# A change to a kernel

A Trainium2 kernel in Tile. Each change is traced through the code before it is run; then its result is given, and at the end why.

## The inputs

From the reference program:

~~~python
D_MODEL = 1024
BATCH = 1
SEQ = 256
DEPTH = 2
GRID_W = 64
CTX_LEN = 256
HEAD_DIM = 64
ROPE_BASE = 10000.0
EPS = 1e-6
NA_HEADS = 8
NA_WIN_ROWS = 8
NA_WIN_COLS = 16
NA_QCOLS = 16
NA_KCOLS = 32
NA_WIDTH = NA_HEADS * HEAD_DIM
SSM_HEADS = 16
SSM_HEADDIM = 64
SSM_D_INNER = SSM_HEADS * SSM_HEADDIM
SSM_STATE = 128
SSM_GROUPS = 2
SSM_CONV = 5
SSM_CONV_CH = SSM_D_INNER + 2 * SSM_GROUPS * SSM_STATE
SCAN_CHUNK = 128
SWA_HEADS = 8
SWA_KV_HEADS = 2
SWA_WINDOW = 128
SWA_BLOCK = 128
SWA_Q = SWA_HEADS * HEAD_DIM
SWA_KV = SWA_KV_HEADS * HEAD_DIM
RET_HEADS = 8
RET_QK_DIM = 64
RET_V_DIM = 128
RET_QK = RET_HEADS * RET_QK_DIM
RET_V = RET_HEADS * RET_V_DIM
EVEN_IN = 3 * NA_WIDTH + SSM_D_INNER + SSM_CONV_CH + 2 * SSM_HEADS
EVEN_OUT = NA_WIDTH + SSM_D_INNER
ODD_IN = SWA_Q + 2 * SWA_KV + 2 * RET_QK + 2 * RET_V
ODD_OUT = SWA_Q + RET_V
D_FF = 2816
N_EXPERTS = 8
TOP_K = 2
D_FF_EXPERT = 3584
kernel_name = "hybrid_diffusion_prefix_backbone"
~~~

The reference program's inputs, by name, type and shape:

~~~text
x: float32 [1, 256, 1024]
c: float32 [1, 1024]
ctx: float32 [1, 256, 1024]
c_ctx: float32 [1024]
ada_w: float32 [2, 1024, 6144]
ada_b: float32 [2, 6144]
norm_attn_g: float32 [2, 1024]
norm_ffn_g: float32 [2, 1024]
ev_w_in: float32 [1, 1024, 4128]
ev_w_out: float32 [1, 1536, 1024]
na_rpb: float32 [1, 8, 15, 31]
ssm_conv_w: float32 [1, 5, 1, 1536]
ssm_conv_b: float32 [1, 1536]
ssm_dt_bias: float32 [1, 2, 16]
ssm_a_log: float32 [1, 2, 16]
ssm_d: float32 [1, 16]
ssm_norm_g: float32 [1, 1024]
ffn_w1: float32 [1, 1024, 2816]
ffn_w3: float32 [1, 1024, 2816]
ffn_w2: float32 [1, 2816, 1024]
od_w_in: float32 [1, 1024, 3840]
od_w_out: float32 [1, 1536, 1024]
swa_sink: float32 [1, 8]
ret_log_decay: float32 [1, 2, 8]
ret_gn_g: float32 [1, 1024]
ret_gn_b: float32 [1, 1024]
moe_router: float32 [1, 1024, 8]
moe_w1: float32 [1, 8, 1024, 3584]
moe_w3: float32 [1, 8, 1024, 3584]
moe_w2: float32 [1, 8, 3584, 1024]
final_g: float32 [1024]
~~~

## The kernel

This version passes the check below. Parts that the changes do not touch are left out, as marked.

~~~python
import math
from contextlib import ExitStack
import numpy as np
import concourse.bass as bass
import concourse.tile as tile
from concourse import mybir
from concourse._compat import with_exitstack
F32 = mybir.dt.float32
F32R = mybir.dt.float32r
I32 = mybir.dt.int32
AF = mybir.ActivationFunctionType
ALU = mybir.AluOpType
AX = mybir.AxisListType
PSUM = bass.MemoryType.PSUM
P = 128
# ... lines 16 to 22 left out
def _const_tables():
# ... lines 24 to 37 left out
    groups = {
        "ca": [("ident", p == r), ("ones", np.ones((P, P))), ("ult", p < r)],
        "ct": [("tle", p <= r), ("tge", p >= r), ("ugt", p > r)],
# ... lines 41 to 79 left out
    A["xt"] = xt.reshape(KD, P, 512).transpose(1, 0, 2)
    cc = np.zeros((P, KD, 32), np.float32)
    cc[:, :, 0] = _cols(c_ctx)
    cc[:, :, 1] = _cols(c[0])
    cc[:, 0, 16] = 1.0
    A["cc"] = cc
    aw = ada_w.reshape(2, KD, P, 3, 2, 2, 512)
    A["ada"] = aw[0].transpose(2, 0, 4, 1, 3, 5).reshape(3, KD, 2, P, 1024)[:2]
    A["ad4"] = aw[0, :, :, 2, 0].reshape(KD, P, 1024)
    ac = aw.reshape(2, 4, 2, P, 3, 2, 2, 512).transpose(0, 4, 6, 5, 1, 3, 2, 7).reshape(2, 3, 4, 4, P, 1024)
    A["adc"] = cat([ac[0, 2, 1::2], ac[1].reshape(12, 4, P, 1024)])
    vec = [_cols(ada_b[0]), _cols(ada_b[1]),
           _cols(norm_attn_g[0]), _cols(norm_attn_g[1]), _cols(norm_ffn_g[0]), _cols(norm_ffn_g[1]),
           _cols(final_g), _cols(ssm_norm_g[0]),
           _cols(ret_gn_g[0]), _cols(ret_gn_b[0]), _cols(ssm_conv_b[0]),
           ssm_conv_w[0, :, 0, :].reshape(5, 12, P).transpose(2, 1, 0).reshape(P, 60),
           _cols(cat([ssm_dt_bias[0].reshape(-1), np.zeros(96, np.float32)]))]
    ld = ret_log_decay[0]
    vec += [np.repeat(ld.reshape(2, 4, 2).transpose(2, 0, 1), 64, axis=0).reshape(P, 8)]
    A["vec"] = cat(vec, axis=1)
    rows = [ssm_a_log[0].reshape(-1), ssm_d[0], swa_sink[0], ld.reshape(-1)]
    A["row"] = cat(rows)[None, :]
    w = ev_w_in[0]
    q, k, v, z, xbc, dt = np.split(w, np.cumsum([512, 512, 512, 1024, 1536])[:].tolist(), axis=1)
    dtp = cat([dt, np.zeros((D, 96), np.float32)], axis=1)
    bx = _blocks(cat([q, k, dtp, xbc, z], axis=1))
    bx[:48] = bx[:48].reshape(3, 2, 2, 4, P, P).transpose(2, 0, 1, 3, 4, 5).reshape(48, P, P)
    A["evx"] = _tiles(bx)
    A["evv"] = v.reshape(4, 2, P, 512).transpose(0, 2, 1, 3).reshape(4, P, 1024)
    for i in range(3):
        A["evo%d" % i] = _tiles(_blocks(ev_w_out[0, 512 * i:512 * i + 512]))
    f = cat([ffn_w1[0].reshape(D, NF, 1, P), ffn_w3[0].reshape(D, NF, 1, P)], axis=2).reshape(D, 2 * NF * P)
    A["f13"] = _tiles(_blocks(f))
    A["f2"] = _tiles(_blocks(ffn_w2[0]))
    w = od_w_in[0]
    q, k, v, rq, rk, rv, rg = np.split(w, np.cumsum([512, 128, 128, 512, 512, 1024])[:].tolist(), axis=1)
    q = q.reshape(D, 2, 4, 64).transpose(0, 2, 1, 3).reshape(D, 512)
    A["odx"] = _tiles(_blocks(cat([k, rk[:, :2 * P], q, v, rk[:, 2 * P:], rq, rg], axis=1)))
    ov = rv.reshape(2, 4, P, 4, 256).transpose(3, 0, 2, 1, 4).reshape(8, P, 1024)
    A["odv"] = ov
    wo = od_w_out[0]
    wq = wo[:512].reshape(2, 4, 64, D).transpose(1, 0, 2, 3).reshape(512, D)
    A["ods"] = _tiles(_blocks(wq))
    A["odr"] = _tiles(_blocks(wo[512:]))
    q0 = np.arange(256)
    kc = np.arange(64)
    qr, qc = q0 // 64, q0 % 64
    c0 = np.clip(qc - 8, 0, 48)
    ok = (kc[None, :] >= c0[:, None]) & (kc[None, :] < c0[:, None] + 16)
    ci = np.clip(kc[None, :] - qc[:, None] + 15, 0, 30)
    dr = np.arange(4)[None, :] - qr[:, None] + 7
    b = na_rpb[0][:, dr[:, :, None], ci[:, None, :]]
    b = np.where(ok[None, :, None, :], b, np.float32(NEG))
    A["nab"] = b.reshape(8, 2, P, 256).transpose(0, 2, 1, 3).reshape(8, P, 512)
    A["rt"] = moe_router[0].reshape(KD, P, NE).transpose(1, 0, 2)
    m13 = cat([moe_w1[0].reshape(NE, 1, 2, 4, P, 7, 512), moe_w3[0].reshape(NE, 1, 2, 4, P, 7, 512)], axis=1)
    A["m13"] = m13.transpose(0, 5, 1, 2, 4, 3, 6).reshape(NE, 7, 4, P, 2048)
    m2 = moe_w2[0].reshape(NE, 7, 2, 2, P, 1024)
    A["m2"] = m2.transpose(0, 1, 2, 4, 3, 5).reshape(NE, 7, 2, P, 2048)
    return {k: np.ascontiguousarray(v, dtype=np.float32) for k, v in A.items()}
VOFF = {}
_o = 0
for _n, _w in (("adab0", 48), ("adab1", 48), ("ga0", 8), ("ga1", 8), ("gf0", 8), ("gf1", 8), ("fin", 8),
               ("sng", 8), ("rgg", 8), ("rgb", 8), ("cvb", 12), ("cvw", 60), ("dtb", 1), ("ldp", 8)):
    VOFF[_n] = (_o, _w)
    _o += _w
@with_exitstack
def tile_backbone(ctx: ExitStack, tc: tile.TileContext, A, out, upto=99, dbg=None):
    nc = tc.nc
    V, S, T, G = nc.vector, nc.scalar, nc.tensor, nc.gpsimd
    NPG, NHP, NW, NA = 22, 4, 3, 2
    GN0 = 5
# ... lines 152 to 158 stand in the diff
    FT = (0,) + (2, 1, 1) * 6 + (3, 3, 3)
    NSPC = 4
    PRO = (1, 3, 5, 7)
    ONG = ((0, 0), (0, 1))
    cp = ctx.enter_context(tc.tile_pool(name="cp", bufs=1))
    c1_guard = tc.tile_pool(name="c1", bufs=1)
    c1 = c1_guard.__enter__()
    ps_guard = tc.tile_pool(name="ps", bufs=1, space=PSUM)
    ps = [ps_guard.__enter__()]
    dr = ctx.enter_context(tc.tile_pool(name="dr", bufs=1, space=bass.MemoryType.DRAM))
    wp_guard = tc.tile_pool(name="wp", bufs=1)
    wp = wp_guard.__enter__()
    NB = {"mm": 2, "ax": 2, "pt": 2, "po": 1, "ada": 1}
    turn = []
    def bank(tag="mm"):
        if turn and tag == "ax":
            turn.append(turn.pop(0))
            tag = turn[0]
        return ps[0].tile([P, 512], F32, tag=tag, name="bk_" + tag, bufs=NB[tag])
    ca = cp.tile([P, A["ca"].shape[1]], F32, name="ca")
    vec = cp.tile([P, A["vec"].shape[1]], F32, name="vec")
    ct = c1.tile([P, A["ct"].shape[1]], F32, tag="ct", name="ct")
    row = c1.tile([P, A["row"].shape[1]], F32, name="row")
    scc = c1.tile([P, KD, 32], F32, tag="scc", name="scc")
    xT = cp.tile([P, KD, 512], F32, name="xT")
    mhalf = cp.tile([P, 16], F32, name="mhalf")
    rtw = cp.tile([P, KD, NE], F32, name="rtw")
    shr = cp.tile([P, NE], F32, name="shr")
    rst1 = cp.tile([P, 2], F32, name="rst1")
    rtp = cp.tile([P, 64], F32, name="rtp")
    logits = cp.tile([P, 16], F32, name="logits")
    G.memset(mhalf, -0.5)
    nc.sync.dma_start(scc, A["cc"])
    for i in range(2):
        nc.sync.dma_start(xT[:, 4 * i:4 * i + 4, :], A["xt"][:, 4 * i:4 * i + 4, :])
    nc.sync.dma_start(ca, A["ca"])
    nc.sync.dma_start(vec, A["vec"])
    held = {"ca": ca, "ct": ct}
    def C(n):
        g, o, w = _CW[n]
        return held[g][:, o:o + w]
    def vc(n):
        o, w = VOFF[n]
        return vec[:, o:o + w]
    ident, ones = C("ident"), C("ones")
    def dump(name, ap):
        if dbg is not None and name in dbg:
            nc.gpsimd.dma_start(dbg[name], ap)
    pool, pages = [None], [None]
    def hp(shape, name, dt=F32):
        return pool[0].tile(shape, dt, tag="hp", name=name, bufs=NHP)
    def pm_(shape):
        return pool[0].tile(shape, F32, tag="Pm", name="Pm", bufs=2)
    def sm_(shape, name):
        t = pool[0].tile([P, 32], F32, tag="sm", name=name, bufs=8)
        n = int(np.prod(shape))
        v = t[:, :n]
        if len(shape) == 2:
            v = v.rearrange("p (a b) -> p a b", a=shape[0])
        return v
    def pg(shape, name, dt=F32, tag="pg"):
        if tag == "pg":
            return pages[0].tile(shape, dt, tag=tag, name=name, bufs=NPG)
        return pool[0].tile(shape, dt, tag=tag, name=name, bufs={"pz": 8, "nab": 2}[tag])
    class Act:
        def __init__(self, n, name, dt=F32, nz=0):
            n = (n + 1) // 2
            self.pg = [pg([P, 2, 512], name, dt, "pz" if i >= n - nz else "pg") for i in range(n)]
        def __call__(self, k, a=0, b=512):
            return self.pg[k // 2][:, k % 2, a:b]
    def araw_tile(tag="araw"):
        return wp.tile([P, 1024], F32, tag=tag, name="araw", bufs=NA if tag == "araw" else NW)
    def split(hi, lo, src):
        a = S.activation(hi, src, AF.Copy)
        v = V.tensor_tensor(lo, src, hi.bitcast(F32), op=ALU.subtract)
# ... lines 234 to 254 left out
    def mm3(o, wh, wl, xh, xl, first, last):
        T.matmul(o, wh, xh, start=first, stop=False)
        T.matmul(o, wh, xl, start=False, stop=False)
        T.matmul(o, wl, xh, start=False, stop=last)
# ... lines 259 to 261 left out
    def ada_load(l, g, k, half, tag="araw"):
        raw = pg([P, 1024], "araw", F32, tag) if tag[0] == "p" else araw_tile(tag)
# ... lines 264 to 271 left out
    def ada_evac(pa, l, g, halves):
        n = 64 * len(halves)
        sb = hp([P, 512], "adas") if l and g else pool[0].tile([P, 512], F32, tag="nab", name="adas", bufs=2)
# ... lines 275 to 314 left out
    def ada_evac2(pa, l, parts):
        n = 32 * len(parts)
        sb = hp([P, 512], "adas")
# ... lines 318 to 395 left out
    def rstd(pst, n, scale, r=None):
        r = sm_([n], "rstd") if r is None else r
        V.tensor_scalar(r, pst, scale, EPS, op0=ALU.mult, op1=ALU.add)
        G.tensor_tensor(r, r, mhalf[:, :n], op=ALU.pow)
        return r
    def diag(r, n, dg=None):
        dg = hp([P, 4, P], "dg") if dg is None else dg
        V.tensor_tensor(dg[:, :n, :], ident[:, None, :].to_broadcast([P, n, P]),
                        r[:, :, None].to_broadcast([P, n, P]), op=ALU.mult)
        return dg[:, :n, :]
    def diag_bcast(o, r, n):
        T.matmul(o, ones, diag(r, n), start=True, stop=True)
    sqs = {}
    def norm_sq(s, k, fresh=True, hold=False):
# ... lines 410 to 413 left out
        else:
            sq = hp([P, 256], "sq")
# ... lines 416 to 430 left out
    def norm_apply(l, w, s, k, pb, hf):
        sh = 0 if w == 0 else 3
        r = slice(s * 256, s * 256 + 256)
        t = hp([P, 256], "nt")
        V.tensor_tensor(t, xT[:, k, r], pb, op=ALU.mult)
        if k % 2:
            S.activation(hf, t, AF.Identity, scale=gs[:, l, w, s, k:k + 1], bias=mcol(l, s, sh, k))
        else:
            V.tensor_scalar(hf, t, gs[:, l, w, s, k:k + 1], mcol(l, s, sh, k), op0=ALU.mult, op1=ALU.add)
    def norm_k(l, w, s, k, pb, hH, hL):
        hf = hp([P, 256], "nh")
# ... lines 442 to 453 left out
    def proj_mm(ws, m, K, xh, xl, pp, a, b, k0=0, k1=None, n=None):
        k1 = K if k1 is None else k1
        for k in range(k0, k1):
            wh, wl = ws.block(m * K + k)
            mm3(pp[:, a:b], wh, wl, xh(k, a, b), xl(k, a, b), k == 0, k == K - 1)
    def layer0():
# ... lines 460 to 464 left out
        for s in range(2):
            pbs.append(bp[:, s * 256:s * 256 + 256])
# ... lines 467 to 471 left out
        def evac_q(m, pp):
            if m < 4:
                S.activation(qH(m), pp, AF.Copy, scale=0.125)
                V.scalar_tensor_tensor(qL(m), pp, 0.125, qH(m).bitcast(F32), op0=ALU.mult, op1=ALU.subtract)
# ... lines 476 to 485 left out
        xn = [pg([P, 2, 512], "xn") for _ in range(4)]
        raws = [[ada_load(0, 0, k, 0, "pg") for k in range(KD)], []]
        ws.block(0)
        for k in range(KD):
            raws[1].append(ada_load(0, 0, k, 1, "pz"))
# ... lines 491 to 494 left out
        def first_norm(half):
# ... lines 496 to 502 left out
            for k in range(4 * half, 4 * half + 4):
                hf = pool[0].tile([P, 512], F32, tag="nab", name="hf", bufs=2)
                for s in range(2):
                    r = slice(s * 256, s * 256 + 256)
                    sc, sh = gs[:, 0, 0, s, k:k + 1], mcol(0, s, 0, k)
                    if s:
                        S.activation(hf[:, r], xn[k // 2][:, k % 2, r], AF.Identity, scale=sc, bias=sh)
# ... lines 510 to 550 left out
        def scores(os, t, q0, k0, k1):
            q, k = (q0, q0 + P), (k0, k1)
            for i, (a, b) in enumerate(((qH, kH), (qH, kL), (qL, kH))):
                for hh, o in enumerate(os):
                    rr = slice(hh * 64, hh * 64 + 64)
                    T.matmul(o, a(t, *q)[rr], b(t, *k)[rr], start=i == 0, stop=i == 2)
        def nattn():
            for t in range(4):
                po = bank("po")
                ptcs = []
                bias = [pool[0].tile([P, 2, 256], F32, tag="nab", name="nab", bufs=2) for _ in range(2)]
                for hh in range(2):
                    nc.sync.dma_start(bias[hh], A["nab"][2 * t + hh].rearrange("p (q k) -> p q k", q=2))
                for qt in range(2):
                    scs = [bank("ax") for _ in range(2)]
                    scores(scs, t, 256 + qt * P, 0, 512)
                    for hh, sc in enumerate(scs):
                        V.tensor_tensor(sc[:, 256:], sc[:, 256:], bias[hh][:, qt, :], op=ALU.add)
                        sm = sm_([4], "sm")
                        V.tensor_reduce(sm[:, 0:1], sc, axis=AX.X, op=ALU.max, negate=True)
                        Pm = pm_([P, 512])
                        S.activation(Pm, sc, AF.Exp, bias=sm[:, 0:1], accum_out=sm[:, 1:2])
                        V.reciprocal(sm[:, 2:3], sm[:, 1:2])
                        V.tensor_scalar(Pm, Pm, sm[:, 2:3], None, op0=ALU.mult)
                        pt = bank("pt")
                        for kt in range(4):
                            T.transpose(pt[:, kt * P:(kt + 1) * P], Pm[:, kt * P:(kt + 1) * P], ident)
                        S.copy(pts[hh][:, :, qt * P:(qt + 1) * P], pt.rearrange("p (t k) -> p t k", t=4))
                    yield
                scs = [bank("ax") for _ in range(2)]
                for qt in range(2):
                    scores([sc[:, qt * 256:qt * 256 + 256] for sc in scs], t, qt * P, 0, 256)
                for sc in scs:
                    sm = sm_([3, 2], "smc")
                    V.tensor_reduce(sm[:, 0, :], sc.rearrange("p (q k) -> p q k", q=2), axis=AX.X, op=ALU.max,
                                    negate=True)
                    Pm = pm_([P, 2, 256])
                    for qt in range(2):
                        S.activation(Pm[:, qt, :], sc[:, qt * 256:qt * 256 + 256], AF.Exp, bias=sm[:, 0, qt:qt + 1],
                                     accum_out=sm[:, 1, qt:qt + 1])
                    V.reciprocal(sm[:, 2, :], sm[:, 1, :])
                    V.tensor_tensor(Pm, Pm, sm[:, 2, :, None].to_broadcast([P, 2, 256]), op=ALU.mult)
                    pt = bank("pt")
                    for qt in range(2):
                        for kt in range(2):
                            T.transpose(pt[:, (kt * 2 + qt) * P:(kt * 2 + qt + 1) * P],
                                        Pm[:, qt, kt * P:(kt + 1) * P], ident)
                    PTc = hp([P, 2, 256], "PTc")
                    S.copy(PTc, pt.rearrange("p (k q) -> p k q", k=2))
                    ptcs.append(PTc)
                for c0, n, src in ((256, 4, pts), (0, 2, ptcs)):
                    for kt in range(n):
                        for i in range(2):
                            T.matmul(po[i * 64:i * 64 + 64, c0:c0 + 256],
                                     vt[:, kt, (2 * t + i) * 64:(2 * t + i) * 64 + 64], src[i][:, kt, :],
                                     start=kt == 0, stop=kt == n - 1)
                yield
                split(nH(t), nL(t), po)
        na_it = nattn()
        pp = proj(8)
        dtT = hp([P, 512], "dtT")
        S.activation(dtT, pp, AF.Identity, bias=vc("dtb"))
        pt = bank("pt")
        for c in range(4):
            T.transpose(pt[:, c * P:(c + 1) * P], dtT[:, c * P:(c + 1) * P], ident)
        dtp = pg([P, 8, 4, 32], "dtp")
        x, u, w1, ln, rc, dt, av, wd = [dtp[:, i] for i in range(8)]
        na = c1.tile([P, 32], F32, name="na")
        V.tensor_copy(x, pt.rearrange("p (c k) -> p c k", c=4)[:, :, 0:32])
        S.activation(u, x, AF.Abs)
        S.activation(u, u, AF.Exp, scale=-1.0)
        S.activation(na, row[:, 0:32], AF.Exp)
        V.tensor_scalar(w1, u, 1.0, None, op0=ALU.add)
        S.activation(ln, w1, AF.Ln)
        V.reciprocal(rc, w1)
        V.tensor_scalar(w1, w1, 1.0, None, op0=ALU.subtract)
        V.tensor_tensor(u, u, w1, op=ALU.subtract)
        V.tensor_tensor(u, u, rc, op=ALU.mult)
        V.tensor_tensor(ln, ln, u, op=ALU.add)
        V.scalar_tensor_tensor(dt, x, 0.0, ln, op0=ALU.max, op1=ALU.add)
        V.scalar_tensor_tensor(av, dt, -1.0, na[:, None, :].to_broadcast([P, 4, 32]), op0=ALU.mult, op1=ALU.mult)
        pst = bank("ax")
        psv = pst[:, :384].rearrange("p (c k) -> p c k", c=4)
        for o, w, a, b in ((0, "tle", 0, 16), (16, "tge", 16, 32), (32, "ugt", 0, 16), (48, "ult", 16, 32),
                           (64, "ones", 0, 32)):
            T.matmul(psv[:, :, o:o + b - a], C(w), av[:, :, a:b], start=True, stop=True)
        ex = c1.tile([P, 4, 96], F32, name="ex")
        S.activation(ex, psv, AF.Exp)
# ... lines 639 to 647 stand in the diff
                T.matmul(pac[32 * i:32 * i + 32, c * P:(c + 1) * P], av[:, c, :], C("tge" if i % 2 else "tle"),
                         start=True, stop=True, tile_position=(0, 32 * i))
        acs = pg([P, 2, 512], "acs")[0:64, 0]
        S.activation(acs, pac[0:64, :], AF.Copy)
        acd = dr.tile([64, 512], F32, name="acd")
        nc.sync.dma_start(acd, acs)
        cacc = Act(12, "cacc")
        cvw, cvb = vc("cvw"), vc("cvb")
        for i, m in enumerate((8, 9, 10, 11, 0, 1, 2, 3, 4, 5, 6, 7)):
            pp = proj(9 + m)
            xp = pp.rearrange("p (s t) -> p s t", s=2)
            acc = cacc(m).rearrange("p (s t) -> p s t", s=2)
            S.activation(acc, xp, AF.Copy, scale=cvw[:, m * 5 + 2:m * 5 + 3])
            for d in (-2, -1, 1, 2):
                a0, a1, b0 = max(0, -d), 256 - max(0, d), max(0, d)
                V.scalar_tensor_tensor(acc[:, :, a0:a1], xp[:, :, b0:b0 + a1 - a0],
                                       cvw[:, m * 5 + d + 2:m * 5 + d + 3], acc[:, :, a0:a1],
                                       op0=ALU.mult, op1=ALU.add)
            if i >= 1:
                next(na_it, None)
        for _ in na_it:
            pass
        for i in range(2):
            nc.sync.dma_start(xT[:, 4 * i:4 * i + 4, :], A["xt"][:, 4 * i:4 * i + 4, :])
        xtok = [pg([P, 1024], "xtok") for _ in range(4)]
        BT = pg([P, 2, 512], "BT")
        CT = pg([P, 2, 512], "CT")
        Btok = pg([P, 4, 2, P], "Btok")
        z = Act(8, "z", F32, 4)
        def hb(ap):
            return ap[:, :, None].to_broadcast([P, ap.shape[1], 64])
        def hv(ap):
            return ap.rearrange("p (h d) -> p h d", d=64)
        def conv_tail(m):
            if m >= 10:
                S.activation(CT[:, m - 10, :], cacc(m), AF.Silu, bias=cvb[:, m:m + 1])
                return
            dst = BT[:, m - 8, :] if m >= 8 else cacc(m)
            S.activation(dst, cacc(m), AF.Silu, bias=cvb[:, m:m + 1])
            pt = bank("pt")
            for c in range(4):
                T.transpose(pt[:, c * P:(c + 1) * P], dst[:, c * P:(c + 1) * P], ident)
            for c in range(4):
                d2 = Btok[:, c, m - 8, :] if m >= 8 else xtok[c][:, m * P:(m + 1) * P]
                if c % 2:
                    S.activation(d2, pt[:, c * P:(c + 1) * P], AF.Copy)
                else:
                    V.tensor_copy(d2, pt[:, c * P:(c + 1) * P])
        def state(c, d, Hprev):
            H = pg([P, 1024], "H")
            if Hprev is not None:
                V.tensor_tensor(hv(H), hv(Hprev), hb(ex[:, c, 64 + d * 16:64 + d * 16 + 16]), op=ALU.mult)
            for g in range(2):
                r = slice(g * 512, g * 512 + 512)
                wx = hp([P, 512], "wx")
                o = d * 16 + g * 8
                V.tensor_tensor(hv(wx), hv(xtok[c][:, r]), hb(wd[:, c, o:o + 8]), op=ALU.mult)
                pt = bank("ax")
                T.matmul(pt, Btok[:, c, g, :], wx, start=True, stop=True)
                if Hprev is None:
                    S.copy(H[:, r], pt)
                else:
                    V.tensor_tensor(H[:, r], H[:, r], pt, op=ALU.add)
            return H
        yo = []
        def yoff(c, d, H):
            for g in range(2):
                r = slice(g * 512, g * 512 + 512)
                pt = bank("ax")
                T.matmul(pt, CT[:, g, c * P:(c + 1) * P], H[:, r], start=True, stop=True)
                tmp = hp([P, 512], "yt")
                V.tensor_tensor(hv(tmp), hv(pt), hb(ex[:, c, d * 16 + g * 8:d * 16 + g * 8 + 8]), op=ALU.mult)
                V.tensor_tensor(yo[c][:, r], yo[c][:, r], tmp, op=ALU.add)
        def ssm1():
            for m in (8, 9, 10, 11, 0, 1, 2, 3, 4, 5, 6, 7):
                conv_tail(m)
                if m % 2:
                    yield
            for c in range(4):
                yo.append(pg([P, 1024], "yo"))
                G.tensor_tensor(hv(yo[c]), hv(xtok[c]), hb(row[:, 32:48]), op=ALU.mult)
            for d, seq in ((1, (1, 0, 3, 2)), (0, (0, 1, 2, 3))):
                H = None
                for n in range(3):
                    H = state(seq[n], d, H)
                    yoff(seq[n + 1], d, H)
                    yield
        ya = []
        psq, bks = [], []
        def gsum(g, parts):
            bks.append(bank("po"))
            for t in range(4):
                for i, sq in enumerate(parts):
                    T.matmul(bks[g][:, t:t + 1], sq[:, t * P:(t + 1) * P], ones[:, 0:1],
                             start=i == 0, stop=i == len(parts) - 1)
        def gdiag(g):
            return diag(rstd(bks[g][:, 0:4], 4, 1.0 / 512), 4)
        def gnorm(g, dg):
            yH, yL = Act(4, "yH", F32R), Act(4, "yL", F32R)
            ya.append((yH, yL))
            pb = bank("ax")
            T.matmul(pb, ones, dg, start=True, stop=True)
            for i in range(4):
                m = g * 4 + i
# ... lines 752 to 767 stand in the diff
                if n < 16:
                    sel = n % 2 * 48 + n // 2 * 2
                    nc.sync.dma_start(Eb[n % 5].rearrange("p a b c -> p (a b c)"),
                                      acd[sel:sel + 2].rearrange("a b -> (a b)").partition_broadcast(P))
            for n in range(3):
                bcast(n)
            for pr in range(8):
# ... lines 775 to 807 stand in the diff
                V.tensor_tensor(z(pr), z(pr), py, op=ALU.mult)
                if pr == 4:
                    gsum(0, psq)
                    psq.clear()
                sq = pm_([P, 512])
                S.activation(sq, z(pr), AF.Square)
                if psq and pr < 7:
                    G.tensor_tensor(psq[0], psq[0], sq, op=ALU.add)
                else:
                    psq.append(sq)
                yield
                if pr == 4:
                    dg = gdiag(0)
                if pr == GN0:
                    gnorm(0, dg)
            gsum(1, psq)
            gnorm(1, gdiag(1))
        s1 = ssm1()
        for m in range(8):
            pp = proj(21 + m)
            S.activation(z(m), pp, AF.Silu)
            next(s1, None)
            next(s1, None)
        for _ in s1:
            pass
        dump("xtok0", xtok[0])
        need(0, 1)
        def out_proj(i, wo, m):
            pp = bank()
            proj_mm(wo, m, 4, *(ya[0] if i else (nH, nL)), pp, 0, 512)
            for _ in range(TKO):
                tick()
            for s in range(2):
                resid(0, 2, m, pp[:, s * 256:s * 256 + 256], s)
        todo = [(i, wo, m) for i in range(2) for wo in [Stream(A["evo%d" % i])] for m in range(8)]
        for i, _ in enumerate(ssm2()):
            for _ in range(TKS if i < 8 else 0):
                tick()
            if todo[0][0] == 0 or ya:
                out_proj(*todo.pop(0))
        dump("ys", z.pg[0])
        for t in todo:
            out_proj(*t)
        wo = Stream(A["evo2"])
        for m in range(2):
            pp = bank()
            proj_mm(wo, m, 4, *ya[1], pp, 0, 512)
            for s in range(2):
                resid(0, 2, m, pp[:, s * 256:s * 256 + 256], s, True)
        need(0, 2)
        fH, fL = Act(8, "fH", F32R), Act(8, "fL", F32R)
        for s in range(2):
            for m in range(2, 8):
                pp = bank()
                proj_mm(wo, m, 4, *ya[1], pp, s * 256, s * 256 + 256)
                resid(0, 2, m, pp[:, s * 256:s * 256 + 256], s, True)
            norm(0, 1, s, fH, fL)
        dump("x1", xT)
        return fH, fL
    def ffn0(hH, hL):
        ws = Stream(A["f13"])
        gH, gL = Act(NF, "gH", F32R, 4), Act(NF, "gL", F32R, 4)
        pre = [bank(), bank(), bank("ax")]
        for s in range(2):
            for i in range(3):
                proj_mm(ws, i, 8, hH, hL, pre[i], s * 256, s * 256 + 256)
        for f in range(NF):
            if f:
                with tc.issue_after(gate[1]):
                    for _ in range(FT[f]):
                        next(bg1, None)
            pp = []
            for i in range(2):
                if pre:
                    pp.append(pre.pop(0))
                    continue
                pp.append(bank())
                proj_mm(ws, 2 * f + i, 8, hH, hL, pp[i], 0, 512)
            sl = hp([P, 512], "fsl")
# ... lines 887 to 908 left out
    def layer1(hH, hL):
        nc.sync.dma_start(rtw, A["rt"])
        for g in ("cA", "cB", "cC"):
            held[g] = pg([P, A[g].shape[1]], g)
            nc.sync.dma_start(held[g], A[g])
        cos, sin = C("cos"), C("sin")
        ws = Stream(A["odx"])
        def rope(dst, src):
            pt = bank("ax")
            T.matmul(pt[:, 0:256], C("perm"), src, start=True, stop=True)
            t1 = hp([P, 2, 256], "rp")
            G.tensor_tensor(t1[:, 0], src, cos, op=ALU.mult)
            V.tensor_tensor(t1[:, 1], pt[:, 0:256], sin, op=ALU.mult)
            V.tensor_tensor(dst, t1[:, 0], t1[:, 1], op=ALU.add)
        lt = pg([P, 8, 64], "lt", F32, "nab")
        def lgam(dst, src, n):
            e, w1, ln, rc = [lt[:, i, :n] for i in range(4)]
            S.activation(e, src, AF.Exp)
            V.tensor_scalar(w1, e, -1.0, 1.0, op0=ALU.mult, op1=ALU.add)
            S.activation(ln, w1, AF.Ln)
            V.reciprocal(rc, w1)
            V.scalar_tensor_tensor(w1, w1, 1.0, e, op0=ALU.subtract, op1=ALU.add)
            V.tensor_tensor(w1, w1, rc, op=ALU.mult)
            V.tensor_tensor(dst, ln, w1, op=ALU.subtract)
# ... lines 933 to 937 left out
        for d in range(2):
            for jt in range(2):
                S.activation(jd[:, d, jt, :], lg[:, d * 8:d * 8 + 8], AF.Exp,
                             scale=C("jb" if d else "jf")[:, jt:jt + 1])
        kT = pm_([P, 512])
        kHL = pg([P, 2, 512], "k1s", F32R)
        kH, kL = kHL[:, 0], kHL[:, 1]
        rkT = Act(4, "rk")
        rqT = pg([P, 4, 256], "rq")
        qH, qL = pg([P, 4, 256], "q1H", F32R, "pz"), pg([P, 4, 256], "q1L", F32R, "pz")
        def evac_rk(m, pp):
            S.activation(rkT(m), pp, AF.Copy, scale=0.125)
# ... lines 950 to 963 left out
        for m in range(4):
            pp = proj(3 + m, 256)
            q = hp([P, 2, 256], "qtmp")
            S.activation(q[:, 0], pp[:, 256:], AF.Copy, scale=0.125)
            rope(q[:, 1], q[:, 0])
            split(qH[:, m, :], qL[:, m, :], q[:, 1])
        v1 = pg([P, 4, P], "v1", F32, "nab")
        rv = [pg([P, 1024], "rv") for _ in range(4)]
        vT = hp([P, 512], "vT")
# ... lines 973 to 977 left out
        def vproj(n):
            pv = [bank() for _ in range(2)]
            for k in range(KD):
# ... lines 981 to 983 left out
                for t in range(4):
                    r = (t * P, (t + 1) * P)
                    o = pv[t // 2][:, t % 2 * 256:t % 2 * 256 + 256]
                    for i, (x, y) in enumerate(((hH, wh), (hH, wl), (hL, wh))):
                        T.matmul(o, x(k, *r), y[:, cs], start=k == 0 and i == 0 and t % 2 == 0,
                                 stop=k == 7 and i == 2, skip_group_check=True)
            for t in range(4):
                S.activation(rv[t][:, n * 256:n * 256 + 256], pv[t // 2][:, t % 2 * 256:t % 2 * 256 + 256], AF.Copy)
        sH, sL = pg([P, 4, 256], "sH", F32R, "pz"), pg([P, 4, 256], "sL", F32R, "pz")
        def swa():
            for t in range(4):
                po = bank("po")
                PTs = [pg([P, 4, 256], "PT", F32, "pz") for _ in range(2)]
                for qt in range(2):
# ... lines 998 to 1004 left out
                    for kv, sc in enumerate(scs):
                        h = t + 4 * kv
                        V.tensor_tensor(sc[:, mr], sc[:, mr], C("m%d" % qt), op=ALU.add)
# ... lines 1008 to 1012 left out
                        S.activation(Pm, sc, AF.Exp, bias=sm[:, 0:1], accum_out=sm[:, 1:2])
                        S.activation(sm[:, 2:3], snk, AF.Exp, bias=sm[:, 0:1])
# ... lines 1015 to 1028 left out
        dec = [pg([P, 2, 2, 256], "dec") for _ in range(4)]
        def decay(h):
            e = dec[h // 2][:, h % 2]
            ef = e.rearrange("p a b -> p (a b)")
            V.tensor_scalar(ef, C("rf"), lg[:, h:h + 1], None, op0=ALU.mult)
            V.scalar_tensor_tensor(ef, C("rb"), lg[:, 8 + h:9 + h], ef, op0=ALU.mult, op1=ALU.add)
            S.activation(ef, ef, AF.Exp)
# ... lines 1036 to 1049 left out
        for m in range(4):
            step(ST[m + 6])
            pp = proj(10 + m, 256)
            rq = hp([P, 256], "rqt")
# ... lines 1054 to 1060 left out
        for d in range(2):
            qd = pg([P, 4, 256], "qd")
            for t in range(4):
                e = hp([P, 256], "qe")
                S.activation(e, C("im" if d else "ip1"), AF.Exp, scale=lgp[:, d * 4 + t:d * 4 + t + 1])
                G.tensor_tensor(qd[:, t, :], rqT[:, t, :], e, op=ALU.mult)
            Q.append(qd)
        kt_ = pg([P, 2, 512], "ktok")
# ... lines 1069 to 1073 left out
        Hr = pg([P, 2, 512], "hr")
        for d in range(2):
            kd = pg([P, 2, 512], "kd")
            for jt in range(2):
                V.tensor_tensor(kd[:, jt, :].rearrange("p (h e) -> p h e", e=64),
                                kt_[:, jt, :].rearrange("p (h e) -> p h e", e=64),
                                jd[:, d, jt, :, None].to_broadcast([P, 8, 64]), op=ALU.mult)
            ph = bank("ax")
            for h in range(8):
                o = ph[(h % 2) * 64:(h % 2) * 64 + 64, (h // 2) * P:(h // 2 + 1) * P]
                for jt in range(2):
                    T.matmul(o, kd[:, jt, h * 64:(h + 1) * 64], rv[jt][:, h * P:(h + 1) * P],
                             start=jt == 0 and h < 2, stop=jt == 1, skip_group_check=True)
            S.copy(Hr[:, d, :], ph)
        yc = [pg([P, 4, 256], "yc", F32, "pz") for _ in range(2)]
        rgs = [wp.tile([P, 4, 256], F32, tag="araw", name="rgs", bufs=NA) for _ in range(2)]
        yH = [pg([P, 4, 256], "yH1", F32R, "pz") for _ in range(2)]
        yL = [pg([P, 4, 256], "yL1", F32R, "pz") for _ in range(2)]
        def ret():
            pst = bank("ada")
            for t in range(4):
# ... lines 1095 to 1112 left out
                for (h, rr), o in zip(heads, bk):
# ... lines 1114 to 1117 left out
                    sq = hp([P, 256], "sqv")
                    S.activation(sq, yv, AF.Square)
                    for q in range(2):
                        T.matmul(pst[:, h * 2 + q:h * 2 + q + 1], sq[:, q * P:(q + 1) * P], ones[:, 0:1],
                                 start=h == 0 and q == 0, stop=True, skip_group_check=True)
                yield
                h = 2 * t + 1
                if h % 4 == 3:
                    g = h // 4
                    r = rstd(pst[:, g * 8:g * 8 + 8], 8, 1.0 / P)
                    for q in range(2):
                        pb = bank("ax")
                        diag_bcast(pb, r[:, q * 4:q * 4 + 4], 4)
                        for i in range(2):
                            hh = g * 4 + q * 2 + i
                            yv = yc[g][:, hh % 4, :]
                            V.scalar_tensor_tensor(yv, yv, vc("rgg")[:, hh:hh + 1], pb[:, i * 256:i * 256 + 256],
                                                   op0=ALU.mult, op1=ALU.mult)
                            V.scalar_tensor_tensor(yv, yv, vc("rgb")[:, hh:hh + 1], rgs[g][:, hh % 4, :],
                                                   op0=ALU.add, op1=ALU.mult)
                            split(yH[g][:, hh % 4, :], yL[g][:, hh % 4, :], yv)
# ... lines 1139 to 1147 left out
        wpool.append(wguard[0].__enter__())
# ... lines 1149 to 1164 left out
        for k in range(KD):
            T.matmul(psh, mcol(1, 1, 3, k).to_broadcast([P, P]), rtw[:, k, :], start=k == 0, stop=k == 7)
# ... lines 1167 to 1174 left out
        def xg_mm(m, xg):
            if m % 2 == 0:
                ptx.append(bank("pt"))
            for t in range(2):
                T.matmul(pl[:, t * 8:t * 8 + 8], xg[:, t * P:(t + 1) * P], rtw[:, m, :], start=m == 0 and t == 0,
                         stop=m == 7, skip_group_check=True)
# ... lines 1181 to 1186 left out
        for m in range(8):
# ... lines 1188 to 1193 left out
            if m in SPL:
                ready.append(split2(*loaded.pop(0), SPC))
# ... lines 1196 to 1198 left out
            xg = hp([P, 256], "xg")
            S.activation(xg, xT[:, m, 256:], AF.Copy, scale=gs[:, 1, 1, 1, m:m + 1])
# ... lines 1201 to 1213 left out
    def dense(o, shs, xh, xl):
        wh, wl = next_w()
        for k in range(4):
            cs = slice(k * 512, k * 512 + 512)
            for t in range(2):
                ts = slice(t * P, t * P + P)
                T.matmul(o[t], xh[:, k, ts], wh[:, cs], start=k == 0, stop=False)
                T.matmul(o[t], xh[:, k, ts], wl[:, cs], start=False, stop=False)
# ... lines 1222 to 1224 left out
    def route():
        rt = hp([P, 256], "rt")
        G.memset(rt[:, 0:112], 0.0)
        rank8 = C("rank8")
        def sv(ap):
            return ap.rearrange("p (t e) -> p t e", t=2)
        def bc(ap):
            return ap[:, :, None].to_broadcast([P, 2, 8])
# ... lines 1233 to 1235 left out
        L, r8 = sv(logits), rank8[:, None, :].to_broadcast([P, 2, 8])
# ... lines 1237 to 1243 left out
        with tc.high_priority():
            top(L, mx[0], mx[1], oh1)
            V.scalar_tensor_tensor(L2, oh1, -3.0e38, L, op0=ALU.mult, op1=ALU.add)
# ... lines 1247 to 1251 left out
            T.matmul(pc[:, 0:24], C("ult"), rt[:, 0:24], start=True, stop=False)
            T.matmul(pc[:, 0:24], ones, rt[:, 32:56], start=False, stop=True)
            V.scalar_tensor_tensor(rtp[:, 32:48], pc[:, 0:16], 1.0, rt[:, 0:16], op0=ALU.add, op1=ALU.mult)
            V.tensor_scalar(rtp[:, 32:48], rtp[:, 32:48], 1.0, None, op0=ALU.subtract)
            for t in range(2):
                V.tensor_scalar(oh0[:, t, 0, :], C("iota"), slot[:, t, 0:1], None, op0=ALU.is_equal)
        V.tensor_copy(rtp[:, 48:56], pc[:, 16:24])
        V.tensor_tensor(rtp[:, 56:58], mx[2], mx[0], op=ALU.subtract)
# ... lines 1260 to 1281 left out
    def fetch():
        loaded.append(plan.pop(0)())
    def prime():
# ... lines 1285 to 1288 left out
        ready.append(split2(*loaded.pop(0), SPC if lead[0] < NSPC else 2048))
# ... lines 1290 to 1302 left out
    for p in (0, 2, 3, 4, 5, 6, 7):
        for c in range(7):
            jobs.append((p, c))
            if p >= 4:
                if job in (1, 5, 9, 13, 17, 20, 23):
                    jobs.append((1, sum(j[0] == 1 for j in jobs)))
# ... lines 1309 to 1314 left out
    for n in range(len(jobs) + 1):
        if n < len(jobs):
            for i in range(4):
                plan.append(lambda p=jobs[n][0], c=jobs[n][1], i=i: load2(w_get(p)[0](c, i), p >= 4))
        if n:
            for q in range(2):
                plan.append(lambda p=jobs[n - 1][0], c=jobs[n - 1][1], q=q, n=n: load2(w_get(p)[1](c, q), p >= 4,
                                                                                 2 if n == len(jobs) else 1))
    def moe(mp, dw, oh0):
        iota, iotd, rank8 = C("iota"), C("iotd"), C("rank8")
# ... lines 1325 to 1330 left out
        def bc(ap):
            return ap[:, :, None].to_broadcast([P, 2, 8])
# ... lines 1333 to 1336 left out
        idx.append(idxi)
# ... lines 1338 to 1340 left out
        hp([P, 256], "nt")
# ... lines 1342 to 1353 left out
        for hf in range(2):
            for t in range(2):
                src = xT[:, 4 * t + 2 * hf:4 * t + 2 * hf + 2, 0:256]
                hi, lo = [hTok[:, i, t, hf * 512:hf * 512 + 512].rearrange("p (a b) -> p a b", a=2) for i in range(2)]
                S.activation(hi, src, AF.Copy, scale=rst1[:, t:t + 1])
                if (hf, t) in ONG:
                    tmp = mp.tile([P, 2, 256], F32, tag="g", name="tmp", bufs=3)
                    G.tensor_scalar(tmp, src, rst1[:, t:t + 1], None, op0=ALU.mult)
                    G.tensor_tensor(lo, tmp, hi.bitcast(F32), op=ALU.subtract)
                else:
                    tok = V.scalar_tensor_tensor(lo, src, rst1[:, t:t + 1], hi.bitcast(F32), op0=ALU.mult, op1=ALU.subtract)
# ... lines 1365 to 1369 left out
        def gather_out(o, blocks, ks):
            ev = []
            for i, k in enumerate(ks):
                sh = mcol(1, 1, 3, k)
                for j, b in enumerate(blocks):
                    w, c = P if len(b) == 2 else 64, (i * len(blocks) + j) * P
                    src, hi = o[:, c:c + w], b[0][:, k, 0:w]
                    a = S.activation(hi, src, AF.Identity, bias=sh)
                    if b[0].dtype != F32:
                        ev.append((b[1][:, k, :] if len(b) == 2 else b[0][:, k, 64:128], src, sh, hi))
            for lo, src, sh, hi in ev:
                v = V.scalar_tensor_tensor(lo, src, sh, hi.bitcast(F32), op0=ALU.add, op1=ALU.subtract)
# ... lines 1382 to 1415 left out
        def stage_a0():
# ... lines 1417 to 1421 left out
            with tc.issue_after(after[0]):
                for t in range(2):
                    S.activation(gd[t], dw[t], AF.Copy, scale=rst1[:, t:t + 1])
# ... lines 1425 to 1439 left out
        with tc.issue_after(after[0]):
            S.activation(mx[0], mx[0], AF.Exp)
        V.tensor_scalar(mx[1], mx[0], 1.0, None, op0=ALU.add)
        V.reciprocal(mx[1], mx[1])
        V.tensor_tensor(mx[0], mx[0], mx[1], op=ALU.mult)
        V.tensor_tensor(oh1, oh1, bc(mx[1]), op=ALU.mult)
        V.tensor_tensor(oh2, oh2, bc(mx[0]), op=ALU.mult)
        V.tensor_tensor(gate, oh1, oh2, op=ALU.add)
        pm3, pr3, pq3 = [pmt[:, i].rearrange("p (a b) -> p a b", a=8) for i in range(3)]
        def rows(ap):
            return ap[:, None, :].to_broadcast([P, 8, 8])
        def colb(ap):
            return ap[:, :, None].to_broadcast([P, 8, 8])
        key, rank, idxf = sm[:, 1, 0:8], sm[:, 1, 8:16], sm[:, 2, 0:8]
        with tc.issue_after(after[1]):
            V.tensor_tensor(key, cnt, C("big0"), op=ALU.add)
        V.tensor_tensor(pm3, rows(key), colb(key), op=ALU.is_gt)
        V.tensor_tensor(pr3, rows(key), colb(key), op=ALU.is_equal)
        V.tensor_tensor(pr3, pr3, C("lt8").rearrange("p (a b) -> p a b", a=8), op=ALU.mult)
        V.tensor_tensor(pr3, pr3, pm3, op=ALU.add)
        V.tensor_reduce(rank, pr3, axis=AX.X, op=ALU.add)
        V.tensor_tensor(pm3, colb(iota8), rows(rank), op=ALU.is_equal)
# ... lines 1462 to 1494 left out
        def prep(specs, blocks, later):
            oh = mk_oh(specs)
            ohT = mk_ohT(oh, specs)
            for k in range(KD):
                if later:
                    fills.append(lambda k=k: gather_k(oh, blocks, k))
# ... lines 1501 to 1503 left out
        def stage_a(blocks, mid=None):
# ... lines 1505 to 1519 left out
            for b, blk in enumerate(blocks):
# ... lines 1521 to 1532 left out
                gl.append((g, 0 if whole else len(blk)))
            return gl
        def stage_t0(gd, g3):
# ... lines 1536 to 1544 left out
            for i in range(4):
                S.activation(gf[:, i * P:(i + 1) * P], p1[:, i * P:(i + 1) * P], AF.Silu, bias=sb4[:, i:i + 1])
# ... lines 1547 to 1550 left out
        def stage_t(gl):
# ... lines 1552 to 1554 left out
            for g, kind in gl:
# ... lines 1556 to 1559 left out
                if kind == 0:
                    gf = mp.tile([P, 4, 64], F32, tag="gh", name="gf", bufs=2)
                    V.tensor_copy(gf, pt[:, 0:256].rearrange("p (a b) -> p a b", a=4))
                    gT.append([gf])
                    continue
                gh = mp.tile([P, 4, P], F32R, tag="gh", name="gh", bufs=2)
                if kind == 2:
                    gl_ = mp.tile([P, 4, P], F32R, tag="gl", name="gl", bufs=2)
                    split(gh.rearrange("p a b -> p (a b)"), gl_.rearrange("p a b -> p (a b)"), pt)
                    gT.append([gh, gl_])
                else:
                    split(gh[:, :, 0:64], gh[:, :, 64:128], pt[:, 0:256].rearrange("p (a b) -> p a b", a=4))
                    gT.append([gh])
# ... lines 1573 to 1595 left out
        def closing(k):
            if k == 0:
                end["ss"] = bank("po")
            if not k and "x" not in end:
                end["sq"], end["x"] = [mp.tile([P, KD, 256], F32, tag="xg", name=n, bufs=4) for n in ("sq", "xf")]
                end["dg"] = hp([P, 4, P], "dg")
# ... lines 1602 to 1609 left out
            with tc.issue_after(a.ins):
                for i in range(KD):
# ... lines 1612 to 1614 left out
                    else:
                        S.activation(o, x, AF.Copy, scale=g)
        def finish(src, gi, ohT, last=False):
            for half in range(2):
# ... lines 1619 to 1621 left out
                S.activation(yhv, src[half], AF.Copy, scale=gsl[:, gi:gi + 1])
                V.scalar_tensor_tensor(ylv, src[half], gsl[:, gi:gi + 1], yhv.bitcast(F32),
                                       op0=ALU.mult, op1=ALU.subtract)
# ... lines 1625 to 1635 left out
                for m in range(2):
                    fills.append(lambda m=m, comb=comb: comb(m))
# ... lines 1638 to 1672 left out
        for p, c in jobs:
# ... lines 1674 to 1682 left out
            def mid():
                if prev is not None:
                    gT.append(stage_t(prev[1]))
# ... lines 1686 to 1693 left out
        V.tensor_copy(base, C("caps"))
        V.tensor_tensor(ov, cntp, base, op=ALU.is_gt)
# ... lines 1696 to 1702 left out
        with tc.For_i(0, nov, 1):
# ... lines 1704 to 1726 left out
            for c in range(7):
                for src in [w13(c, i) for i in range(4)] + [w2(c, q) for q in range(2)]:
                    plan.append(lambda src=src: load2(src, False))
# ... lines 1730 to 1738 left out
        for k in range(0, KD, 2):
            xk = xf[:, k:k + 2, :]
            V.tensor_tensor(xk, xk, pb[:, None, :].to_broadcast([P, 2, 256]), op=ALU.mult)
            nc.sync.dma_start(out[:, k:k + 2, :], xk)
    wguard = [None]
    with tc.tile_pool(name="pgp", bufs=1) as pgp:
        pool[0] = pgp
        pages.append(tc.tile_pool(name="pgr", bufs=1, side="right"))
# ... lines 1747 to 1754 left out
    if upto >= 4:
        with tc.tile_pool(name="mp", bufs=1, reuse_waits="tile") as mp:
# ... lines 1757 to 1776 left out
~~~

## The check

Each version is built for the chip and then run in the instruction-level simulator with its race detector on. The run must end, and the outputs must be finite and agree with the reference within bounds. A version can fail by a data race, a semaphore race, a deadlock, NaN or inf, wrong values, a read of memory that it has not written, or a refusal by the build. The simulator fills memory that was never written with NaN and refuses most reads of bytes that still belong to an earlier tile. Tile gives a tile its slot at its first write; tiles of one tag take their slots in the order in which the code first writes them, while other ready work may be reordered; a deadlock over slots is found when the kernel is built.

## Change 1, to the kernel above

~~~diff
--- before.py
+++ after.py
@@ -152,7 +152,6 @@
     WPRE = (3, 7)
     TKP, TKO, TKS = range(6, 29, 3), 0, 1
     ST = (1, 1, 1, 1, 1, 1, 1, 1, 0, 0)
-    ONACT = ((0, 0), (0, 1), (1, 1))
     AHEAD, LEAD, NWT, PRE, SPL = 1, 4, 11, (1, 3, 5, 7), (1, 3)
     LEADS = (6, 6, 6, 6, 5)
     SPC, ODP = 512, 2
@@ -639,9 +638,8 @@
         V.tensor_tensor(wd, ex[:, :, 32:64], dt, op=ALU.mult)
         V.tensor_scalar(rc, dt, 1e-37, None, op0=ALU.max)
         S.activation(ln, rc, AF.Ln)
-        lndt, lnda, acj = ln, x, w1
-        V.tensor_copy(acj, psv[:, :, 0:32])
-        V.tensor_tensor(lnda, lndt, psv[:, :, 0:32], op=ALU.subtract)
+        lnda = x
+        V.tensor_tensor(lnda, ln, psv[:, :, 0:32], op=ALU.subtract)
         pac = bank("ax")
         for i in range(2):
             for c in range(4):
@@ -752,16 +750,16 @@
                 V.scalar_tensor_tensor(z(m), z(m), vc("sng")[:, m:m + 1], pb, op0=ALU.mult, op1=ALU.mult)
                 split(yH(i), yL(i), z(m))
         def ssm2():
-            cbf = pg([P, 4, 2, P], "cbf")
-            cbb = pg([P, 4, 2, P], "cbb")
+            cbf = pg([P, 2, 4, P], "cbf")
+            cbb = pg([P, 2, 4, P], "cbb")
             for g in range(2):
                 pt = bank("ax")
                 for c in range(4):
                     r = slice(c * P, (c + 1) * P)
                     T.matmul(pt[:, r], BT[:, g, r], CT[:, g, r], start=True, stop=True)
                 ptv = pt.rearrange("p (c k) -> p c k", c=4)
-                V.tensor_tensor(cbf[:, :, g, :], ptv, C("tle")[:, None, :].to_broadcast([P, 4, P]), op=ALU.mult)
-                V.tensor_tensor(cbb[:, :, g, :], ptv, C("tge")[:, None, :].to_broadcast([P, 4, P]), op=ALU.mult)
+                V.tensor_tensor(cbf[:, g], ptv, C("tle")[:, None, :].to_broadcast([P, 4, P]), op=ALU.mult)
+                V.tensor_tensor(cbb[:, g], ptv, C("tge")[:, None, :].to_broadcast([P, 4, P]), op=ALU.mult)
             yield
             Eb = [pg([P, 2, 4, P], "E") for _ in range(5)]
             def bcast(n):
@@ -775,33 +773,20 @@
                 g = pr // 4
                 py = bank("pt")
                 for d in range(2):
-                    Es = []
                     E2 = Eb[(2 * pr + d) % len(Eb)]
                     bcast(2 * pr + d + 3)
                     for hh in range(2):
                         o = d * 16 + 2 * pr + hh
                         E = E2[:, hh]
-                        onact = (d, hh) in ONACT
                         for c in range(4):
-                            if onact:
-                                S.activation(E[:, c, :], E[:, c, :], AF.Relu, scale=-1.0,
-                                             bias=acj[:, c, o:o + 1])
-                            else:
-                                V.tensor_scalar(E[:, c, :], E[:, c, :], lnda[:, c, o:o + 1],
-                                                lndt[:, c, o:o + 1], op0=ALU.add, op1=ALU.min)
-                        S.activation(E, E, AF.Exp, scale=-1.0 if onact else 1.0)
-                        V.tensor_tensor(E, E, (cbb if d else cbf)[:, :, g, :], op=ALU.mult)
-                        xh = [xtok[c][:, (2 * pr + hh) * 64:(2 * pr + hh + 1) * 64] for c in range(4)]
-                        if onact:
-                            xd = hp([P, 4, 64], "xd")
-                            for c in range(4):
-                                G.tensor_scalar(xd[:, c, :], xh[c], dt[:, c, o:o + 1], None, op0=ALU.mult)
-                            xh = [xd[:, c, :] for c in range(4)]
-                        Es.append((xh, E))
+                            S.activation(E[:, c, :], E[:, c, :], AF.Exp, bias=lnda[:, c, o:o + 1])
+                    V.scalar_tensor_tensor(E2, E2, 3.0e38, (cbb if d else cbf)[:, None, g].to_broadcast([P, 2, 4, P]),
+                                           op0=ALU.min, op1=ALU.mult)
                     for c in range(4):
                         for hh in range(2):
-                            T.matmul(py[hh * 64:hh * 64 + 64, c * P:(c + 1) * P], Es[hh][0][c],
-                                     Es[hh][1][:, c, :], start=d == 0 and c == 0, stop=False, skip_group_check=True)
+                            T.matmul(py[hh * 64:hh * 64 + 64, c * P:(c + 1) * P],
+                                     xtok[c][:, (2 * pr + hh) * 64:(2 * pr + hh + 1) * 64], E2[:, hh, c, :],
+                                     start=d == 0 and c == 0, stop=False, skip_group_check=True)
                 for c in range(4):
                     T.matmul(py[:, c * P:(c + 1) * P], yo[c][:, pr * P:(pr + 1) * P], ident, start=False, stop=True,
                              skip_group_check=True)
~~~

### Trace

1. Hunks in order.
- Hunk 1 removes the constant `ONACT`.
- Hunk 2 removes `lndt`, `acj` and the copy `V.tensor_copy(acj, psv[:, :, 0:32])`. `lnda` stays the slice `x` of `dtp`, now `ln - psv[:, :, 0:32]`.
- Hunk 3 reshapes `cbf`, `cbb` (tag "pg") from [P,4,2,P] to [P,2,4,P]; the writes go to `cbf[:, g]`, `cbb[:, g]`.
- Hunk 4 replaces the clamp-then-Exp with an Exp biased by `lnda`, followed by one `scalar_tensor_tensor` (min with 3.0e38, then multiply by the mask). It removes the `xd` tiles (tag "hp") and the GpSimd multiplies. The matmuls into `py` (tag "pt") read `xtok` directly.

2. Hunks 1 and 2, names. `ONACT`, `acj` and `lndt` are used in the printed code only in lines that hunks 2 and 4 remove. `ln` is written by `S.activation(ln, rc, AF.Ln)` just above. `x` was last read by `V.scalar_tensor_tensor(dt, x, 0.0, ln, ...)`, before it is overwritten. The subtract has one PSUM input, `psv`. The removed copy was a second VectorE read of `pst`; the remaining subtract still reads it after the matmuls, and `pst` is released after its last reader.

3. Hunk 3, shapes. Both layouts hold 2·4·128 fp32 = 4096 bytes per partition. `cbf[:, g]` is [P,4,P], the shape of `ptv`. The trips g=0 and g=1 write both halves before the `yield`, so every byte is written before the `pr` loop reads it.

4. Hunk 4, operands. `cbf[:, None, g]` is [P,1,4,P], broadcast to [P,2,4,P] with step 0 over `hh`. It has three free dims, and (c,k) is contiguous in the new layout. Both inputs are in SBUF and start at partition 0, so they share a quadrant. The bias `lnda[:, c, o:o+1]` is an fp32 [P,1] pointer. `o = d*16 + 2*pr + hh` runs from 0 (pr=0, d=0) through 24 (pr=4, d=1, hh=0) to 31 (pr=7, d=1, hh=1), inside 32 columns.

5. Slots and ordering. `Eb` has five tiles. At pr=0, d=0 the code uses `Eb[0]` and loads n=3 into `Eb[3]`. At pr=1, d=0 it uses `Eb[2]` and loads n=5 into `Eb[0]`, whose matmul readers were traced earlier, so Tile orders the DMA after them. At pr=7, d=1 it uses n=15 → `Eb[0]`; `bcast(18)` is skipped by `n < 16`. Removing `xd` lowers the demand on "hp". `xtok` was already written in `conv_tail` before `ssm2`. The start flags on `py` are as before: `start=d == 0 and c == 0` for each `hh`, on quadrants 0-1 and 2-3.

6. What `E` holds. `acd` rows come from `pac`, with `av` as the stationary operand and "tle" or "tge" as the moving one. Row o, column (c,i) is therefore cum[i], the within-chunk cumulative sum of `av`. For d=0, `sel = pr*2` selects rows 2pr, 2pr+1 ("tle", forward heads). For d=1, `sel = 48 + pr*2` selects "tge" with `av` columns 16 onward. After the broadcast, E[j,c,i] = cum[i]. `psv[:, :, 0:32]` on partition j is cum[j].

7. Unmasked entries. The old VectorE path gave exp(min(cum[i] + ln dt[j] − cum[j], ln dt[j])). The old ScalarE path gave exp(−relu(cum[j] − cum[i])), with dt applied through `xd`. Since `av = -dt * na` ≤ 0, cum[i] − cum[j] ≤ 0 wherever the mask is 1 (j ≤ i for "tle", j ≥ i for "tge"). There the new exp(cum[i] − cum[j] + ln dt[j]) is the same value up to rounding. Heads that used the ScalarE path now get dt through Ln and Exp. The Trainium skill page "ScalarE: Activation LUTs" gives Exp errors of up to about 165 ULP on the chip, about 2e-5 relative, which is small against the values themselves.

8. Masked entries. Can the argument overflow, now that the clamp is gone? For d=0 and j > i, the argument is ln dt[j] + Σ dt·na over rows i+1..j, up to 127 terms. fp32 Exp overflows above about 88.7. That needs a mean dt·na above roughly 0.7 across a chunk. `na = exp(a_log)` and `dt = softplus(...)`; the input values are not printed. With na=16 and dt=0.05 the sum is 127·0.8 = 102, which overflows. With na=4 and dt=0.02 it is 10, which does not. The kernel covers 32 head-directions and 4 chunks, so only the fastest-decaying head has to cross the limit. Both old paths clamped before Exp, which was the only bound on this argument. Overflow in some corner entries is likely but depends on the data.

9. Following an inf. `S.activation(E[:, c, :], ..., AF.Exp, bias=...)` writes +inf to SBUF in those corners. The next instruction on that tile computes min(inf, 3.0e38) = 3.0e38. It then multiplies by `cbf`, which at masked positions is (B·C)·0 = ±0, from finite `ptv`. 3.0e38·0 = 0, so no inf·0 NaN forms. The matmul receives zeros there, and the outputs stay finite. Large finite values below the overflow point meet the same zero. At unmasked positions E ≤ dt, so the min has no effect and the product cannot overflow.

10. The transient inf. Between the Exp and the min, `E2` holds inf, and the `scalar_tensor_tensor` reads it as an input. The check counts NaN or inf among its failures, and option E covers values on the way as well as outputs. The passing code avoided any non-finite intermediate here by clamping before Exp; the change moves the clamp after it. The printed lines remove the inf before it reaches a matmul, but not before it is written and read. Whether the simulator rejects a non-finite intermediate, the Trainium skill does not say.

11. Weighing. Steps 2 to 5 close the candidates for races, slots, unwritten reads and illegal operands. Step 7 shows that unmasked values match the old ones. The one open point is the unclamped Exp. If the decay sums stay under about 88, or if only outputs are tested for finiteness, `op0=ALU.min` against 3.0e38 and the zero mask close it and the version passes. If a fast head overflows, as step 8 makes likely, inf is written by ScalarE and read by VectorE at the first `pr` trip holding such a head. That is the first fault met, and the forecast is inf on the way, with a pass as a close second.

Verdict before the run: it produces NaN or inf (chance of passing: 45 in 100).

### Result

The version produced NaN or inf.

~~~text
NonfiniteError: dt.float32@E_2419_set:[[1024, 128], [1, 128]]_acted has 3984 nonfinite elements, 24.31640625%
~~~

## Trying a fix

Step 8 found this fault. Tile `E_2419` is one of the five `Eb` tiles; the write is its first 128 columns, hh=0 and c=0. Its 3984 bad elements of 16384 fit inside the masked triangle of 8128. A bound before the Exp is needed.

~~~diff
--- before.py
+++ after.py
@@ -780,5 +780,7 @@
                         E = E2[:, hh]
                         for c in range(4):
-                            S.activation(E[:, c, :], E[:, c, :], AF.Exp, bias=lnda[:, c, o:o + 1])
+                            V.tensor_scalar(E[:, c, :], E[:, c, :], lnda[:, c, o:o + 1], 80.0,
+                                            op0=ALU.add, op1=ALU.min)
+                    S.activation(E2, E2, AF.Exp)
                     V.scalar_tensor_tensor(E2, E2, 3.0e38, (cbb if d else cbf)[:, None, g].to_broadcast([P, 2, 4, P]),
                                            op0=ALU.min, op1=ALU.mult)
~~~

The argument is capped at 80, so Exp stays near 5.5e34 at most, and the zero mask turns that into 0. Unmasked arguments are at most ln dt, far below 80, so they are untouched. No tile is added. What remains at risk is the part of the change that the inf hid: rounding of `lnda` now reaches every head, and later steps had not yet run. Chance of passing: 88 in 100.

The patched version passed the check.

The patched version passed, which confirms that a bound of 80 before the Exp removes the non-finite block. It cures the fault for the check and was not run on a chip. It gives up the bias inside the Exp: VectorE now adds `lnda`. The min with 3.0e38 stays without effect. One correction: "hh=0 and c=0" is not in the message, which gives 128 columns at row step 1024 but no offset.

## Why change 1 failed

The deciding rule comes from the message: a non-finite activation result stops the run, whatever follows. Before the change the argument was bounded ahead of the Exp, with `op1=ALU.min` against `lndt` or with `AF.Relu`.

By the code the objection is the checker's alone: `op0=ALU.min` with 3.0e38 and the zero mask would turn each inf into 0 before any matmul (not run).

On a chip. Only the checker objects to this; by the code and the pages no harm to the result on a chip follows (not run).

The trace in hindsight. Steps 8 and 10 decided it, and both hold on the point that matters: the overflow is possible once the clamp is gone, and the inf is written before the min reads it. Step 8 rested on guessed values of `na` and `dt`, since the inputs are not printed; the first result confirms the overflow. Step 10's open doubt is settled: the simulator rejects a non-finite intermediate at the activation's output. Step 9's claim that the outputs stay finite with the inf present was not run. The values in step 7 are borne out only through the patched version, which adds the same `lnda` before the Exp and passed.

To carry over. When a change moves a clamp from before an Exp to after it, bound the Exp argument at the positions that the mask later zeroes; above about 88.7 the activation writes inf, and the simulator stops there even if a later min and mask would remove it.
